# A change to a kernel

A Trainium2 kernel in raw Bass. Each change is traced through the code before it is run; then its result is given, and at the end why.

## The inputs

From the reference program:

~~~python
D_MODEL = 1024
BATCH = 1
SEQ = 512
DEPTH = 1
GRID_W = 64
MEM_LEN = 256
HEAD_DIM = 64
N_Q_HEADS = D_MODEL // HEAD_DIM
N_KV_HEADS = 4
GQA_GROUP = N_Q_HEADS // N_KV_HEADS
Q_WIDTH = N_Q_HEADS * HEAD_DIM
KV_WIDTH = N_KV_HEADS * HEAD_DIM
N_FOURIER_GROUPS = 4
FOURIER_GROUP_DIM = 128
FOURIER_WIDTH = N_FOURIER_GROUPS * FOURIER_GROUP_DIM
IN_WIDTH = Q_WIDTH + 2 * KV_WIDTH + FOURIER_WIDTH + 2 * D_MODEL
ROPE_AXIS_DIM = HEAD_DIM // 2
ROPE_THETA = 10000.0
Q_BLOCK = 128
N_CROSS_HEADS = 4
CROSS_HEAD_DIM = 64
CROSS_WIDTH = N_CROSS_HEADS * CROSS_HEAD_DIM
D_FF = 2816
RMS_EPS = 1e-6
kernel_name = "hybrid_fnet_axial_gqa_macaron_encoder"
_drawn_inputs = setup_inputs
def setup_inputs(seed: int = 0) -> dict:
    key = jax.random.key(seed)
    ks = iter(jax.random.split(key, 32))
    f32 = jnp.float32
    def dense(shape):
        return jax.random.normal(next(ks), (DEPTH,) + shape, f32) * (shape[0] ** -0.5)
    def gain(shape):
        return 1.0 + 0.1 * jax.random.normal(next(ks), shape, f32)
    return {
        "x": jax.random.normal(next(ks), (BATCH, SEQ, D_MODEL), f32),
        "mem": jax.random.normal(next(ks), (BATCH, MEM_LEN, D_MODEL), f32),
        "g_ffn1": gain((DEPTH, D_MODEL)),
        "w1_gate": dense((D_MODEL, D_FF)),
        "w1_up": dense((D_MODEL, D_FF)),
        "w1_down": dense((D_FF, D_MODEL)),
        "g_mix": gain((DEPTH, D_MODEL)),
        "w_in": dense((D_MODEL, IN_WIDTH)),
        "q_gain": gain((DEPTH, HEAD_DIM)),
        "k_gain": gain((DEPTH, HEAD_DIM)),
        "w_fourier_branch": dense((FOURIER_WIDTH, D_MODEL)),
        "w_attn_branch": dense((Q_WIDTH, D_MODEL)),
        "w_out": dense((D_MODEL, D_MODEL)),
        "g_cross": gain((DEPTH, D_MODEL)),
        "g_mem": gain((DEPTH, D_MODEL)),
        "w_cq": dense((D_MODEL, CROSS_WIDTH)),
        "w_ck": dense((D_MODEL, CROSS_WIDTH)),
        "w_cv": dense((D_MODEL, CROSS_WIDTH)),
        "w_co": dense((CROSS_WIDTH, D_MODEL)),
        "g_ffn2": gain((DEPTH, D_MODEL)),
        "w2_gate": dense((D_MODEL, D_FF)),
        "w2_up": dense((D_MODEL, D_FF)),
        "w2_down": dense((D_FF, D_MODEL)),
        "g_final": gain((D_MODEL,)),
    }
def setup_inputs(seed=0):
    import zlib
    import numpy as np
    out = dict(_drawn_inputs(seed))
    spreads = {}
    factors = {'q_gain': 8.0, 'k_gain': 8.0, 'g_cross': 5.5, 'g_mem': 3.931, 'g_ffn2': 5.153}
    for name, (base, spread) in spreads.items():
        noise = np.random.default_rng([zlib.crc32(name.encode()), seed]).standard_normal(out[name].shape)
        drawn = base * np.exp(spread * noise) if base else spread * noise
        out[name] = __import__('jax').numpy.asarray(drawn.astype(out[name].dtype))
    for name, factor in factors.items():
        out[name] = (out[name] * factor).astype(out[name].dtype)
    return out
~~~

## The kernel

This version passes the check below. Parts that the changes do not touch are left out, as marked.

~~~python
from contextlib import ExitStack
import numpy as np
import concourse.bass as bass
from concourse import mybir
ACT = mybir.ActivationFunctionType
ALU = mybir.AluOpType
AX = mybir.AxisListType
F32 = mybir.dt.float32
F32R = mybir.dt.float32r
P = 128
TOKENS = 512
D_MODEL = 1024
D_TILES = D_MODEL // P
MEM_LEN = 256
HEAD_DIM = 64
N_HEADS = 16
N_KV = 4
N_CROSS = 4
# ... lines 19 to 21 left out
PAIRS = D_TILES // 2
GROUPS = 4
EPS = 1e-6
# ... lines 25 to 27 left out
CHUNK = D_TILES * COLS
# ... lines 29 to 33 left out
C_IN = C_DOWN1 + 4 * PAIRS
# ... lines 35 to 43 left out
def encoder_block(nc, xT, memT, stream, gains, head_gains, rope, channel_dft, identity, outT):
    with ExitStack() as ctx:
        base = -(-nc.sbuf_base // 32) * 32
        def at(name, shape, kib, dt=F32):
            return nc.alloc_sbuf_tensor_at(name, shape, dt, offset=base + int(kib * KIB))
# ... lines 49 to 58 left out
        SM = 68
# ... lines 60 to 64 left out
        head_gain = at("head_gain", [P, 8], SM + 2.75)
        ch_raw = at("ch_raw", [P, 2 * P], SM + 3)
        ch_hi = at("ch_hi", [P, 2 * P], SM + 4, F32R)
        ch_lo = at("ch_lo", [P, 2 * P], SM + 5, F32R)
        row_max = at("row_max", [P, 2, 4], SM + 6)
        T = SM + 6.25
        newton = at("newton", [P, TOKENS], T + 2)
        neg_half = at("neg_half", [P, TOKENS], T + 4)
# ... lines 73 to 76 left out
        up_t = at("up_t", [P, 2, TOKENS], T + 8)
        V = T + 12
        x_hi = at("x_hi", [P, D_TILES, TOKENS], V, F32R)
        x_lo = at("x_lo", [P, D_TILES, TOKENS], V + 16, F32R)
        ff_hi = at("ff_hi", [P, FF_TILES, TOKENS], V + 32, F32R)
        ff_lo = at("ff_lo", [P, FF_TILES, TOKENS], V + 76, F32R)
        kq = at("kq", [P, 10, TOKENS], V + 32)
        v_t = at("v_t", [P, 2, TOKENS], V + 52)
# ... lines 85 to 91 stand in the diff
        hsq_hi = at("hsq_hi", [P, 2, TOKENS], V + 104, F32R)
        hsq_lo = at("hsq_lo", [P, 2, TOKENS], V + 108, F32R)
        hneg_half = at("hneg_half", [P, 2, TOKENS], V + 112)
        hrsq = at("hrsq", [P, 2, TOKENS], V + 116)
# ... lines 96 to 122 stand in the diff
            v_shape = [P, keys // P, 3 * HEAD_DIM]
            v_kib = keys // P * 0.75
# ... lines 125 to 141 stand in the diff
        final_t = at("final_t", [P, D_TILES, TOKENS], V)
        ps_a, ps_b, ps_c, ps_d = (psum(f"ps_{c}") for c in "abcd")
        stat = ps_d[:, 1, :]
        x_loaded = [sem(f"x_loaded{i}") for i in range(PAIRS)]
        gains_loaded = sem("gains_loaded")
        consts_loaded = sem("consts_loaded")
        rope_loaded = sem("rope_loaded")
        mem_loaded = sem("mem_loaded")
        first_half = {step: sem(f"first_half_{step}") for step in ("loaded", "hi", "lo")}
        stored = sem("stored")
        consts_set = sem("consts_set")
        ch_hi_made, ch_lo_made = sem("ch_hi_made"), sem("ch_lo_made")
# ... lines 154 to 156 left out
        chunk_used = sem("chunk_used")
        FREE = 1
        def sems(tag, *steps):
            return {step: sem(f"{tag}_{step}") for step in steps}
        norm_sems = sems("norm", "h_new0", "h_new1", "tile0", "x_hi", "squared", "x_lo", "summed", "stat",
# ... lines 162 to 164 left out
        class Norm:
            def __init__(self, earlier, earlier_updates, earlier_tile0):
                self.before = {step: norm_adds.get(step, 1) * earlier for step in norm_sems}
# ... lines 168 to 171 left out
            def at(self, step, value):
                return norm_sems[step], value + self.before[step]
        norms = {"ffn1": Norm(0, 0, 0), "mix": Norm(1, 0, 0), "cross": Norm(2, 1, 1), "ffn2": Norm(3, 2, 2),
# ... lines 175 to 177 left out
        pr = sems("proj", "out", "v_turned", "v_tok", "y_full", "y_hi", "f_hi", "f_lo", "a_full",
                  "a_hi", "a_lo")
        hd = sems("head", "sq", "sq_hi", "sq_lo", "stat", "neg_half", "root", "y_sq", "t_mul", "factor",
                  "scaled", "shuffled", "mul", "roped")
        mm = sems("mem", "squared", "sum", "stat", "neg_half", "root", "newton", "factor", "normed", "hi", "lo")
# ... lines 183 to 191 left out
        def convert_hi(act, b, q, cols=CHUNK, first=False):
            act.wait_ge(raw_loaded[b], 16 * q + 16)
            if not first:
                act.wait_ge(chunk_used, 2 * q + b - 1)
            nc.scalar.activation(w_hi[b][:, 0:cols], raw[b][:, 0:cols], ACT.Copy).then_inc(w_hi_made, 1)
        def convert_lo(dve, b, q, cols=CHUNK):
            dve.wait_ge(w_hi_made, 2 * q + b + 1)
            nc.vector.tensor_tensor(w_lo[b][:, 0:cols], raw[b][:, 0:cols],
                                    w_hi[b][:, 0:cols].bitcast(F32), ALU.subtract).then_inc(w_lo_made, 1)
# ... lines 201 to 210 left out
        pipes = (ps_a, ps_b)
        y_pipes = (ps_c, ps_d, ps_a, ps_b)
        dft_pipes = (ps_c, ps_b)
        co_banks = [ps[:, m, :] for ps in (ps_a, ps_b, ps_c, ps_d) for m in range(2)]
        class Attention:
# ... lines 216 to 220 left out
                self.s = sems(tag, "consts", "k_hi", "k_all", "v_hi", "v_all", "q_hi", "q_hi2", "q_lo", "s_full",
                              "row_max", "diag", "shift", "shift_in", "st_full", "p", "p_hi0", "p_hi1", "p_lo", "pv",
                              "log_denom", "inv_denom", "o")
            def kv(self, i):
                return self.buffers[i // self.per_kv % len(self.buffers)]
            def half(self, i):
                return slice(HEAD_DIM * (i % 2), HEAD_DIM * (i % 2) + HEAD_DIM)
        main = Attention("main", N_HEADS, TOKENS, kq[:, 2:10, :], kq[:, 2:10, :], kq[:, 0:2, :], v_tok[:, :, :],
                         kv_main, N_HEADS // N_KV, p_main)
        cross = Attention("crossatt", N_CROSS, MEM_LEN, cross_q[:, :, :], cross_o[:, :, :], cross_k[:, :, :],
                          cross_v[:, :, :], kv_cross, 1, p_cross)
        LOW, HIGH = slice(0, HEAD_DIM), slice(HEAD_DIM, P)
# ... lines 233 to 240 left out
        def _(sp):
# ... lines 242 to 255 left out
            half = CHUNK // 2
            sp.dma_start(raw[0][:, 0:half], stream[0, :, 0:half]).then_inc(first_half["loaded"], 16)
            for p in range(PAIRS):
                sp.dma_start(h[:, 2 * p:2 * p + 2, :], xT[:, 2 * p:2 * p + 2, :]).then_inc(x_loaded[p], 16)
                if p == 1:
                    sp.dma_start(raw[0][:, half:], stream[0, :, half:]).then_inc(raw_loaded[0], 16)
# ... lines 262 to 269 left out
            sp.wait_ge(chunk_used, C_BRANCH + 4 * (PAIRS - 1) + 1)
            sp.dma_start(mem[:, :, :], memT).then_inc(mem_loaded, 16)
# ... lines 272 to 275 left out
            for ready, first_tile, end in ((out_ready, 0, 2), (out_ready, 2, 4), (pool_out, DVE_TILES, 7),
                                           (out_ready, 4, DVE_TILES), (pool_out, 7, D_TILES)):
                sp.wait_ge(ready, end - (DVE_TILES if ready is pool_out else 0))
                sp.dma_start(outT[:, first_tile:end, :], final_t[:, first_tile:end, :]).then_inc(stored, 16)
# ... lines 280 to 294 stand in the diff
                    .then_inc(hd["mul"], 1)
                nc.gpsimd.tensor_tensor(rotated[:, :, :], normed[:, :, :], wide(rope_cos[:, :]), ALU.mult)\
                    .then_inc(hd["mul"], 1)
# ... lines 298 to 307 stand in the diff
                for i in range(at_.heads):
                    for j in range(at_.pairs):
                        two = slice(2 * j, 2 * j + 2)
                        pool.wait_ge(at_.s[f"p_hi{j}"], i + 1)
                        minus(p_lo[i % 2][:, two, :], at_.p_raw[:, two, :], p_hi[i % 2][:, two, :])\
                            .then_inc(at_.s["p_lo"], 1)
                    g = i // 4 + 1
                    if at_ is main and g < N_KV and i % 4 in (0, 2):
                        k1, k2, v1, v2 = at_.buffers[g % 2]
                        pool.wait_ge(at_.s["p_lo"], 2 * i + 2)
                        if i % 4 == 0:
                            pool.wait_ge(at_.s["k_hi"], 3 * (g + 1))
                            minus(k1[HIGH, :], at_.k_tiles[at_.half(g), g // 2, :], k1[at_.half(g), :])\
                                .then_inc(at_.s["k_all"], 1)
                            pool.wait_ge(at_.s["k_all"], g + 1)
                        else:
                            pool.wait_ge(at_.s["v_hi"], 2 * (g + 1))
                            values = at_.v_rows[:, :, HEAD_DIM * g:HEAD_DIM * (g + 1)]
# ... lines 326 to 335 stand in the diff
                pool.wait_ge(*n.at("squared", d + 1))
                pool.wait_ge(*n.at("summed", d + 1))
                nc.gpsimd.tensor_tensor(square_sum[:, :], square_sum[:, :], squares[d % 2][:, :], ALU.add)\
                    .then_inc(n["summed"], 1)
            pool.wait_ge(*norms["final"].at("factor", 1))
            pool.wait_ge(gained, D_TILES - DVE_TILES)
            for d in range(DVE_TILES, D_TILES):
                nc.gpsimd.tensor_tensor(final_t[:, d, :], final_t[:, d, :], row_factor[:, :], ALU.mult)\
                    .then_inc(pool_out, 1)
        @block.scalar
        def _(act):
            def copy(out, in_, scale=1.0):
                return nc.scalar.activation(out, in_, ACT.Copy, scale=scale)
            def high(n, gain_row, d, ready):
                act.wait_ge(*ready)
                copy(x_hi[:, d, :], h[:, d, :], gain[:, gain_row, d:d + 1]).then_inc(n["x_hi"], 1)
            def square(n, d, m, ready):
                act.wait_ge(*ready)
                act.wait_ge(*n.at("summed", d))
                nc.scalar.activation(squares[m][:, :], h[:, d, :], ACT.Square).then_inc(n["squared"], 1)
# ... lines 356 to 359 left out
            def inverse_root(out, neg_half_mean):
                return nc.scalar.activation(out, neg_half_mean, ACT.Abs_reciprocal_sqrt, scale=-2.0)
            def root(n, then=None):
                act.preload_act_table(ACT.Abs_reciprocal_sqrt)
                act.wait_ge(*n.at("neg_half", 1))
                inverse_root(rsq[:, :], neg_half[:, :]).then_inc(n["root"], 1)
                if then is not None:
                    act.preload_act_table(then)
# ... lines 368 to 392 left out
            act.dma_start(head_gain[:, :], head_gains).then_inc(consts_loaded, 16)
            act.dma_start(ident[:, :], identity).then_inc(consts_loaded, 16)
            act.dma_start(ch_raw[:, :], channel_dft).then_inc(consts_loaded, 16)
# ... lines 396 to 398 left out
            for d in range(D_TILES):
                if d == 0:
                    act.wait_ge(first_half["loaded"], 16)
                    copy(w_hi[0][:, 0:CHUNK // 2], raw[0][:, 0:CHUNK // 2]).then_inc(first_half["hi"], 1)
                if d == 4:
                    act.wait_ge(raw_loaded[0], 16)
                    copy(w_hi[0][:, CHUNK // 2:], raw[0][:, CHUNK // 2:]).then_inc(w_hi_made, 1)
                high(n, 0, d, (x_loaded[d // 2], 16))
            for d in range(D_TILES):
                if d == 0:
# ... lines 409 to 457 stand in the diff
                if g >= len(at_.buffers):
                    act.wait_ge(at_.s["st_full"], at_.pairs * at_.per_kv * (g - 1))
                copy(k1[LOW, :], source).then_inc(at_.s["k_hi"], 1)
                copy(k1[HIGH, :], source).then_inc(at_.s["k_hi"], 1)
                copy(k2[LOW, :], source).then_inc(at_.s["k_hi"], 1)
            def v_high(at_, g):
                k1, k2, v1, v2 = at_.buffers[g % len(at_.buffers)]
                values = at_.v_rows[:, :, HEAD_DIM * g:HEAD_DIM * (g + 1)]
                if g >= len(at_.buffers):
                    act.wait_ge(at_.s["pv"], at_.per_kv * (g - 1))
                copy(v1[:, :, LOW], values).then_inc(at_.s["v_hi"], 1)
                copy(v1[:, :, 2 * HEAD_DIM:], values).then_inc(at_.s["v_hi"], 1)
            def q_high(at_, i):
                source = at_.q_tiles[at_.half(i), i // 2, :]
                if i >= 4:
                    act.wait_ge(at_.s["st_full"], at_.pairs * (i - 3))
                copy(q1[i % 4][LOW, :], source).then_inc(at_.s["q_hi"], 1)
            def shift_in(at_, i):
                act.wait_ge(at_.s["shift"], i + 1)
                copy(q2[i % 4][HIGH, :], shift_bank[HIGH, :]).then_inc(at_.s["shift_in"], 1)
# ... lines 478 to 485 left out
            def second_high(at_, i):
                if at_.pairs == 2:
# ... lines 488 to 490 left out
                    copy(p_hi[i % 2][:, 2:4, :], at_.p_raw[:, 2:4, :]).then_inc(at_.s["p_hi1"], 1)
            def invert(at_, i):
                e = at_.half(i)
                act.wait_ge(at_.s["pv"], i + 1)
# ... lines 495 to 500 stand in the diff
                        invert(at_, i - 2)
                    exponentials(at_, i)
                    if i + 1 < at_.heads:
                        shift_in(at_, i + 1)
                    second_high(at_, i)
                    if i + 3 < at_.heads:
                        q_high(at_, i + 3)
# ... lines 508 to 512 left out
                    if at_ is main and i == N_HEADS - 3:
                        convert_hi(act, 1, C_BRANCH // 2)
                for i in (at_.heads - 2, at_.heads - 1):
                    before[i]()
                    invert(at_, i)
            act.preload_act_table_set("natural_log_exp_and_others")
            for tt in range(4):
# ... lines 520 to 533 stand in the diff
            def split_x(tiles):
                act.wait_ge(main.s["pv"], N_HEADS - (tiles[0] == 0))
                for k in tiles:
                    copy(x_hi[:, k, :], h[:, k, :], gain[:, 1, k:k + 1]).then_inc(br["x_hi"], 1)
            attention(main, {N_HEADS - 2: lambda: None, N_HEADS - 1: lambda: split_x(range(4))})
            split_x(range(4, D_TILES))
            convert_hi(act, 0, C_BRANCH // 2 + 1)
            act.preload_act_table(ACT.Sigmoid)
            act.wait_ge(main.s["o"], N_HEADS)
            for half in range(2):
                s = slice(4 * half, 4 * half + 4)
                copy(o_hi[:, s, :], main.out_tiles[:, s, :]).then_inc(br["o_hi"], 1)
            def branch(m, last):
                q = C_BRANCH // 2 + 2 * m
                act.wait_ge(br["gf_out"], m + 1 + FREE)
                nc.scalar.activation(gf_t[:, :, :], gf_t[:, :, :], ACT.Sigmoid).then_inc(br["sig_f"], 1)
                convert_hi(act, 1, q + 1)
                act.wait_ge(br["ga_out"], m + 1 + FREE)
                nc.scalar.activation(ga_t[:, :, :], ga_t[:, :, :], ACT.Sigmoid).then_inc(br["sig_a"], 1)
                convert_hi(act, 0, q + 2, CHUNK if last else BRANCH_K[0] * COLS)
                if last:
                    act.wait_ge(mem_loaded, 16)
                    nc.scalar.activation(mem_sq[:, :, :], mem[:, :, :], ACT.Square).then_inc(mm["squared"], 1)
# ... lines 557 to 559 left out
                copy(m_hi[:, bass.ds(2 * m, 2), :], merged_t[:, :, :]).then_inc(br["m_hi"], 1)
# ... lines 561 to 608 left out
        def _(dve):
            def tt(out, a, b, op):
                return nc.vector.tensor_tensor(out, a, b, op)
            def minus(out, a, hi):
                return tt(out, a, hi.bitcast(F32), ALU.subtract)
# ... lines 614 to 641 left out
            def factor(n):
                dve.wait_ge(*n.at("stat", 1))
                half_mean(neg_half[:, :], stat, D_MODEL).then_inc(n["neg_half"], 1)
                dve.wait_ge(*n.at("neg_half", 1))
                refine(row_factor[:, :], rsq[:, :], neg_half[:, :], newton[:, :], n["root"], n["newton"],
                       n["factor"], n.before["root"])
            rf = wide(row_factor[:, :])
# ... lines 649 to 663 left out
            def down(n, gain_row, c0, p, last, end):
# ... lines 665 to 669 left out
                dve.wait_ge(chunk_used, c0 + 4 * p + 4)
# ... lines 671 to 689 left out
            half = CHUNK // 2
            for d in range(D_TILES):
                if d == 0:
                    dve.wait_ge(first_half["hi"], 1)
                    minus(w_lo[0][:, 0:half], raw[0][:, 0:half], w_hi[0][:, 0:half]).then_inc(first_half["lo"], 1)
                if d == 4:
                    dve.wait_ge(w_hi_made, 1)
                    minus(w_lo[0][:, half:], raw[0][:, half:], w_hi[0][:, half:]).then_inc(w_lo_made, 1)
                low(n, 0, d)
            for d in range(D_TILES):
                if d == 0:
# ... lines 701 to 762 stand in the diff
                dve.wait_ge(at_.s["k_hi"], 3 * (g + 1))
                minus(k1[HIGH, :], at_.k_tiles[e, g // 2, :], k1[e, :]).then_inc(at_.s["k_all"], 1)
            def v_low(at_, g):
                k1, k2, v1, v2 = at_.buffers[g % len(at_.buffers)]
                dve.wait_ge(at_.s["v_hi"], 2 * (g + 1))
                values = at_.v_rows[:, :, HEAD_DIM * g:HEAD_DIM * (g + 1)]
                minus(v2[:, :, LOW], values, v1[:, :, LOW]).then_inc(at_.s["v_all"], 1)
                minus(v2[:, :, 2 * HEAD_DIM:], values, v1[:, :, LOW]).then_inc(at_.s["v_all"], 1)
            def q_high(at_, i):
                if i >= 4:
                    dve.wait_ge(at_.s["st_full"], at_.pairs * (i - 3))
                nc.vector.tensor_copy(q1[i % 4][HIGH, :], at_.q_tiles[at_.half(i), i // 2, :])\
                    .then_inc(at_.s["q_hi2"], 1)
            def q_low(at_, i):
                dve.wait_ge(at_.s["q_hi"], i + 1)
                dve.wait_ge(at_.s["q_hi2"], i + 1)
                e = at_.half(i)
                minus(q2[i % 4][LOW, :], at_.q_tiles[e, i // 2, :], q1[i % 4][e, :]).then_inc(at_.s["q_lo"], 1)
            def row_maxima(at_, i, j):
                tiles, bank = score_tiles(at_, j)
                dve.wait_ge(at_.s["s_full"], at_.steps * i + j + 1)
                nc.vector.tensor_reduce(row_max[:, i % 2, tiles[0]:tiles[-1] + 1], bank, AX.X, ALU.max)\
                    .then_inc(at_.s["row_max"], 1)
            def diagonal(at_, i):
                dve.wait_ge(at_.s["row_max"], at_.steps * (i + 1))
                if i >= 1:
                    dve.wait_ge(at_.s["shift"], i)
                nc.vector.scalar_tensor_tensor(diag[:, :, :], wide(ident[:, :], 4), -1.0,
                                               row_max[:, i % 2, :].unsqueeze(2).to_broadcast([P, 4, P]),
                                               ALU.mult, ALU.mult).then_inc(at_.s["diag"], 1)
            def probabilities(at_, i):
                if i >= 2:
                    dve.wait_ge(at_.s["pv"], i - 1)
                dve.wait_ge(at_.s["p"], at_.pairs * i + 1)
                nc.vector.tensor_copy(p_hi[i % 2][:, 0:2, :], at_.p_raw[:, 0:2, :]).then_inc(at_.s["p_hi0"], 1)
            def normalize(at_, i):
# ... lines 799 to 804 stand in the diff
                    if later:
                        row_maxima(at_, i + 2, 0)
                    if i >= 2:
                        normalize(at_, i - 2)
                    probabilities(at_, i)
                    if later and at_.steps == 2:
                        row_maxima(at_, i + 2, 1)
                    if i + 3 < at_.heads:
                        q_high(at_, i + 3)
                    if later:
                        diagonal(at_, i + 2)
                    if i + 3 < at_.heads:
                        q_low(at_, i + 3)
                    if at_ is main and i == N_HEADS - 3:
                        convert_lo(dve, 1, C_BRANCH // 2)
                    if at_ is cross and i == 1:
                        convert_lo(dve, 1, C_CK // 2 + 1)
# ... lines 822 to 842 stand in the diff
                s = slice(2 * half, 2 * half + 2)
                minus(a_lo[:, s, :], dft_pipes[half][:, :, :], a_hi[:, s, :]).then_inc(pr["a_lo"], 1)
            def split_x(tiles):
                for k in tiles:
                    dve.wait_ge(br["x_hi"], k + 1)
                    nc.vector.scalar_tensor_tensor(x_lo[:, k, :], h[:, k, :], gain[:, 1, k:k + 1],
                                                   x_hi[:, k, :].bitcast(F32), ALU.mult, ALU.subtract)\
# ... lines 850 to 853 left out
            for half in range(2):
                s = slice(4 * half, 4 * half + 4)
                dve.wait_ge(br["o_hi"], half + 1)
                minus(o_lo[:, s, :], main.out_tiles[:, s, :], o_hi[:, s, :]).then_inc(br["o_lo"], 1)
            def branch(m, last):
                q = C_BRANCH // 2 + 2 * m
                dve.wait_ge(chunk_used, 2 * q + 2)
                tt(gf_t[:, :, :], ps_b[:, :, :], rf, ALU.mult).then_inc(br["gf_out"], 1)
                convert_lo(dve, 1, q + 1)
                dve.wait_ge(br["sig_f"], m + 1)
                tt(gf_t[:, :, :], ps_a[:, :, :], gf_t[:, :, :], ALU.mult).then_inc(br["yf"], 1)
                dve.wait_ge(chunk_used, 2 * q + 3)
                tt(ga_t[:, :, :], ps_d[:, :, :], rf, ALU.mult).then_inc(br["ga_out"], 1)
# ... lines 867 to 870 left out
                dve.wait_ge(chunk_used, 2 * q + 4)
                tt(ga_t[:, :, :], ps_c[:, :, :], ga_t[:, :, :], ALU.mult).then_inc(br["ya"], 1)
                dve.wait_ge(br["yf"], m + 1 + FREE)
                dve.wait_ge(br["ya"], m + 1 + FREE)
                tt(merged_t[:, :, :], gf_t[:, :, :], ga_t[:, :, :], ALU.add).then_inc(br["merged"], 1)
# ... lines 876 to 955 left out
        def _(pe):
            def sum_rows(n):
                pe.wait_ge(*n.at("summed", D_TILES + 1))
                nc.tensor.matmul(stat, ones[:, :], square_sum[:, :], start=True, stop=True).then_inc(n["stat"], 1)
# ... lines 960 to 1036 left out
            def scores(at_, i, j):
                k1, k2, v1, v2 = at_.kv(i)
                if j == 0:
                    pe.wait_ge(at_.s["k_all"], i // at_.per_kv + 1)
                    pe.wait_ge(at_.s["q_hi"], i + 1)
                    pe.wait_ge(at_.s["q_hi2"], i + 1)
                if at_.steps * i + j >= 1:
                    pe.wait_ge(at_.s["row_max"], at_.steps * i + j)
                tiles, bank = score_tiles(at_, j)
                for t, qt in enumerate(tiles):
                    last = nc.tensor.matmul(bank[:, t, :], q1[i % 4][:, qt * P:(qt + 1) * P], k1[:, :],
                                            start=True, stop=True)
                last.then_inc(at_.s["s_full"], 1)
            def shift(at_, i):
                pe.wait_ge(at_.s["diag"], i + 1)
                if i >= 1:
                    pe.wait_ge(at_.s["shift_in"], i)
                nc.tensor.matmul(shift_bank, pick[:, :], diag[:, :, :], start=True, stop=True)\
                    .then_inc(at_.s["shift"], 1)
            def turned_scores(at_, i):
                k1, k2, v1, v2 = at_.kv(i)
# ... lines 1058 to 1070 left out
            def values(at_, i, j):
                k1, k2, v1, v2 = at_.kv(i)
# ... lines 1073 to 1083 left out
            def attention(at_, before_last):
                pe.wait_ge(at_.s["consts"], 4 * len(at_.buffers))
# ... lines 1086 to 1100 left out
            pe.wait_ge(ch_lo_made, 1)
            pe.wait_ge(hd["neg_half"], 5 + FREE)
            for g0 in (0, 2):
                pe.wait_ge(pr["f_lo"], g0 // 2 + 1)
                for tt_ in range(4):
                    if y_pipes[tt_] is ps_b:
                        pe.wait_ge(pr["out"], 8)
                    for g in (g0, g0 + 1):
                        last = product(y_pipes[tt_][:, g // 2, (g % 2) * COLS:(g % 2 + 1) * COLS],
                                       part((f_hi, f_lo), g, slice(tt_ * P, (tt_ + 1) * P)), (ch_hi[:, :], ch_lo[:, :]),
# ... lines 1111 to 1121 stand in the diff
                    for tt_ in range(4):
                        if i == 0:
                            pe.wait_ge(pr["out"], 9 + tt_ if g < 2 else 12)
                        s = slice(tt_ * TOKENS, (tt_ + 1) * TOKENS)
                        last = product(dft_pipes[g // 2][:, g % 2, :],
                                       part((y_hi, y_lo), tt_, slice(g * COLS + i * P, g * COLS + (i + 1) * P)),
                                       (w_hi[i][:, s], w_lo[i][:, s]), i == 0 and tt_ == 0, i == 1 and tt_ == 3)
                    if g == GROUPS - 1 and i == 0:
                        last.then_inc(chunk_used, 1)
                    if i == 1 and g % 2 == 1:
                        last.then_inc(pr["a_full"], 1)
                    if (i, g) in between:
                        between[i, g]()
            pe.drain().then_inc(chunk_used, 1)
            def first_fourier_branch():
                pe.wait_ge(main.s["row_max"], 2 * N_HEADS)
                fourier_branch(C_BRANCH)
            def fourier_branch(c):
# ... lines 1140 to 1143 left out
                last.then_inc(chunk_used, 1)
            attention(main, first_fourier_branch)
            def branch(m, last_turn):
                c = C_BRANCH + 4 * m
                pe.wait_ge(w_lo_made, c + 2)
                pe.wait_ge(br["gf_out"], m + FREE)
# ... lines 1150 to 1153 left out
                last.then_inc(chunk_used, 1)
# ... lines 1155 to 1306 left out
~~~

## The check

Each version is built for the chip and then run in the instruction-level simulator with its race detector on. The run must end, and the outputs must be finite and agree with the reference within bounds. A version can fail by a data race, a semaphore race, a deadlock, NaN or inf, wrong values, a read of memory that it has not written, or a refusal by the build. The simulator fills memory that was never written with NaN and refuses most reads of bytes that still belong to an earlier tile.

## Change 1, to the kernel above

~~~diff
--- before.py
+++ after.py
@@ -85,7 +85,7 @@
         f_t = at("f_t", [P, GROUPS, TOKENS], V + 56)
         f_lo = at("f_lo", [P, GROUPS, TOKENS], V + 56, F32R)
         f_hi = at("f_hi", [P, GROUPS, TOKENS], V + 64, F32R)
-        v_tok = at("v_tok", [P, 4, N_KV * HEAD_DIM], V + 88)
+        v_tok = at("v_tok", [P, 4, N_KV * HEAD_DIM], V + 82)
         rope_cos = at("rope_cos", [P, TOKENS], V + 96)
         rope_sin = at("rope_sin", [P, TOKENS], V + 98)
         hsq = at("hsq", [P, 2, TOKENS], V + 100)
@@ -96,27 +96,27 @@
         hnewton = at("hnewton", [P, 2, TOKENS], T)
         shuffled = at("shuffled", [P, 2, TOKENS], T + 4)
         rotated = at("rotated", [P, 2, TOKENS], T + 8)
-        normed = at("normed", [P, 2, TOKENS], V + 92)
-        mem = at("mem", [P, D_TILES, MEM_LEN], V + 72)
-        mem_sq = at("mem_sq", [P, D_TILES, MEM_LEN], V + 80)
-        mem_hi = at("mem_hi", [P, D_TILES, MEM_LEN], V + 56, F32R)
-        mem_lo = at("mem_lo", [P, D_TILES, MEM_LEN], V + 64, F32R)
-        msum = at("msum", [P, MEM_LEN], V + 48)
-        mneg_half = at("mneg_half", [P, MEM_LEN], V + 49)
-        mrsq = at("mrsq", [P, MEM_LEN], V + 50)
-        mnewton = at("mnewton", [P, MEM_LEN], V + 51)
-        cross_k = at("cross_k", [P, 2, MEM_LEN], V + 88)
-        cross_v = at("cross_v", [P, 2, MEM_LEN], V + 90)
+        normed = at("normed", [P, 2, TOKENS], V + 86)
+        mem = at("mem", [P, D_TILES, MEM_LEN], V + 96)
+        mem_sq = at("mem_sq", [P, D_TILES, MEM_LEN], V + 64)
+        mem_hi = at("mem_hi", [P, D_TILES, MEM_LEN], V + 72, F32R)
+        mem_lo = at("mem_lo", [P, D_TILES, MEM_LEN], V + 80, F32R)
+        msum = at("msum", [P, MEM_LEN], V + 92)
+        mneg_half = at("mneg_half", [P, MEM_LEN], V + 93)
+        mrsq = at("mrsq", [P, MEM_LEN], V + 94)
+        mnewton = at("mnewton", [P, MEM_LEN], V + 95)
+        cross_k = at("cross_k", [P, 2, MEM_LEN], V + 60)
+        cross_v = at("cross_v", [P, 2, MEM_LEN], V + 62)
         y_hi = at("y_hi", [P, 4, 2 * TOKENS], V, F32R)
         y_lo = at("y_lo", [P, 4, 2 * TOKENS], V + 16, F32R)
-        a_hi = at("a_hi", [P, GROUPS, TOKENS], V + 72, F32R)
-        a_lo = at("a_lo", [P, GROUPS, TOKENS], V + 80, F32R)
+        a_hi = at("a_hi", [P, GROUPS, TOKENS], V + 96, F32R)
+        a_lo = at("a_lo", [P, GROUPS, TOKENS], V + 64, F32R)
         p_hi = [at(f"p_hi{b}", [P, 4, TOKENS], V + 8 * b, F32R) for b in range(2)]
         p_lo = [at(f"p_lo{b}", [P, 4, TOKENS], V + 16 + 8 * b, F32R) for b in range(2)]
         p_main = at("p_main", [P, 4, TOKENS], V + 56)
         p_cross = at("p_cross", [P, 2, TOKENS], V + 72)
         diag = at("diag", [P, 4, P], T + 6, F32R)
-        q_at = (V + 52, V + 92, V + 116, T)
+        q_at = (V + 52, V + 90, V + 114, T)
         q1 = [at(f"q1_{b}", [P, TOKENS], q_at[b], F32R) for b in range(4)]
         q2 = [at(f"q2_{b}", [P, TOKENS], q_at[b] + 2, F32R) for b in range(4)]
         def kv_buffer(tag, kib, keys):
@@ -125,17 +125,17 @@
             return (at(f"k1_{tag}", [P, keys], kib, F32R), at(f"k2_{tag}", [P, keys], kib + keys / 256, F32R),
                     at(f"v_hi_{tag}", v_shape, kib + keys / 128, F32R),
                     at(f"v_lo_{tag}", v_shape, kib + keys / 128 + v_kib, F32R))
-        kv_main = [kv_buffer(f"m{b}", V + 96 + 10 * b, TOKENS) for b in range(2)]
-        kv_cross = [kv_buffer(f"c{b}", V + 96 + 5 * b, MEM_LEN) for b in range(N_CROSS)]
+        kv_main = [kv_buffer(f"m{b}", V + 72 + 32 * b, TOKENS) for b in range(2)]
+        kv_cross = [kv_buffer(f"c{b}", V + 94 + 5 * b, MEM_LEN) for b in range(N_CROSS)]
         denom = at("denom", [P, TOKENS], T + 4)
         cross_q = at("cross_q", [P, 2, TOKENS], V + 32)
         cross_o = at("cross_o", [P, 2, TOKENS], V + 36)
         co_hi = at("co_hi", [P, 2, TOKENS], V + 80, F32R)
         co_lo = at("co_lo", [P, 2, TOKENS], V + 84, F32R)
-        o_hi = at("o_hi", [P, D_TILES, TOKENS], V + 56, F32R)
-        o_lo = at("o_lo", [P, D_TILES, TOKENS], V + 88, F32R)
+        o_hi = at("o_hi", [P, D_TILES, TOKENS], V + 72, F32R)
+        o_lo = at("o_lo", [P, D_TILES, TOKENS], V + 104, F32R)
         m_hi = at("m_hi", [P, D_TILES, TOKENS], V + 32, F32R)
-        m_lo = at("m_lo", [P, D_TILES, TOKENS], V + 104, F32R)
+        m_lo = at("m_lo", [P, D_TILES, TOKENS], V + 48, F32R)
         gf_t = at("gf_t", [P, 2, TOKENS], T)
         ga_t = at("ga_t", [P, 2, TOKENS], T + 4)
         merged_t = at("merged_t", [P, 2, TOKENS], T + 8)
@@ -280,15 +280,20 @@
             sp.wait_ge(stored, 5 * 16)
         @block.gpsimd
         def _(pool):
-            def fill_all(semaphore, fills):
+            def fill_all(semaphore, fills, before=0):
                 for n, (out, value) in enumerate(fills):
-                    if n:
-                        pool.wait_ge(semaphore, n)
+                    if before + n:
+                        pool.wait_ge(semaphore, before + n)
                     nc.gpsimd.memset(out.bitcast(F32), value).then_inc(semaphore, 1)
             fill_all(consts_set, [(head_ones[:, :], 0.0), (pick[:, :], 0.0),
                                   (ones[:, :], 1.0), (head_ones[LOW, LOW], 1.0), (head_ones[HIGH, HIGH], 1.0),
                                   (pick[:, 64:96], 1.0)])
+            def constants(at_, buffers, before=0):
+                fill_all(at_.s["consts"], [fill for k1, k2, v1, v2 in buffers for fill in (
+                    (k2[HIGH, :], 0.0), (k2[64:65, :], 1.0),
+                    (v1[:, :, HIGH], 1.0), (v2[:, :, HIGH], 0.0))], before)
             pool.wait_ge(rope_loaded, 32)
+            constants(main, kv_main[:1])
             with pool.Fori(0, 5) as s:
                 pool.wait_ge(hd["shuffled"], s + 1)
                 nc.gpsimd.tensor_tensor(shuffled[:, :, :], shuffled[:, :, :], wide(rope_sin[:, :]), ALU.mult)\
@@ -298,10 +303,6 @@
                 wait_apart(pool, hd["mul"], 2 * s + 2)
                 nc.gpsimd.tensor_tensor(kq[:, bass.ds(2 * s, 2), :], shuffled[:, :, :], rotated[:, :, :], ALU.add)\
                     .then_inc(hd["roped"], 1)
-            def constants(at_):
-                fill_all(at_.s["consts"], [fill for k1, k2, v1, v2 in at_.buffers for fill in (
-                    (k2[HIGH, :], 0.0), (k2[64:65, :], 1.0),
-                    (v1[:, :, HIGH], 1.0), (v2[:, :, HIGH], 0.0))])
             def minus(out, a, hi):
                 return nc.gpsimd.tensor_tensor(out, a, hi.bitcast(F32), ALU.subtract)
             def low_parts(at_):
@@ -326,10 +327,11 @@
                             minus(v2[:, :, LOW], values, v1[:, :, LOW]).then_inc(at_.s["v_all"], 1)
                             minus(v2[:, :, 2 * HEAD_DIM:], values, v1[:, :, LOW]).then_inc(at_.s["v_all"], 1)
             pool.wait_ge(hd["roped"], 5)
-            constants(main)
+            constants(main, kv_main[1:], 4)
             low_parts(main)
             pool.wait_ge(chunk_used, C_OUT + PAIRS)
-            constants(cross)
+            pool.wait_ge(mm["lo"], D_TILES)
+            constants(cross, kv_cross)
             low_parts(cross)
             n = norms["ffn2"]
             for d in range(D_TILES):
@@ -409,49 +411,6 @@
                     convert_hi(act, 1, 0, first=True)
                 square(n, d, d % 2, (x_loaded[d // 2], 16))
             ffn("ffn1", "mix", C_FFN1, 1, False)
-            act.wait_ge(chunk_used, C_IN)
-            act.dma_start(rope_cos[:, :], rope[0]).then_inc(rope_loaded, 16)
-            act.dma_start(rope_sin[:, :], rope[1]).then_inc(rope_loaded, 16)
-            root(norms["mix"])
-            def square_heads(s):
-                act.wait_ge(pr["out"], s + 1 if s == 0 else s + 2)
-                if s >= 1:
-                    act.wait_ge(hd["stat"], s)
-                nc.scalar.activation(hsq[:, :, :], kq[:, 2 * s:2 * s + 2, :], ACT.Square).then_inc(hd["sq"], 1)
-                act.wait_ge(hd["sq"], s + 1)
-                copy(hsq_hi[:, :, :], hsq[:, :, :]).then_inc(hd["sq_hi"], 1)
-            def head_root(s):
-                act.wait_ge(hd["stat"], s + 1)
-                if s >= 1:
-                    act.wait_ge(hd["t_mul"], s)
-                nc.scalar.activation(hneg_half[:, :, :], ps_c[:, :, :], ACT.Copy, bias=-0.5 * EPS,
-                                     scale=-0.5 / HEAD_DIM).then_inc(hd["neg_half"], 1)
-                act.wait_ge(hd["neg_half"], s + 1 + FREE)
-                if s >= 1:
-                    act.wait_ge(hd["scaled"], s)
-                inverse_root(hrsq[:, :, :], hneg_half[:, :, :]).then_inc(hd["root"], 1)
-                act.wait_ge(hd["root"], s + 1)
-                nc.scalar.activation(hnewton[:, :, :], hrsq[:, :, :], ACT.Square).then_inc(hd["y_sq"], 1)
-            q0 = C_IN // 2
-            act.wait_ge(consts_loaded, 48)
-            copy(ch_hi[:, :], ch_raw[:, :]).then_inc(ch_hi_made, 1)
-            convert_hi(act, 0, q0 + 1)
-            square_heads(0)
-            convert_hi(act, 1, q0 + 1)
-            for u in range(2, 6):
-                convert_hi(act, u % 2, q0 + u // 2 + 1)
-                square_heads(u - 1)
-                if u == 2:
-                    act.wait_ge(pr["v_turned"], 1)
-                    copy(v_tok[:, :, :].rearrange("p a b -> p (a b)"),
-                         ps_d[:, :, :].rearrange("p a b -> p (a b)")).then_inc(pr["v_tok"], 1)
-                head_root(u - 2)
-            convert_hi(act, 0, q0 + 4)
-            act.wait_ge(pr["out"], 7)
-            copy(f_hi[:, 0:2, :], f_t[:, 0:2, :]).then_inc(pr["f_hi"], 1)
-            head_root(4)
-            act.wait_ge(pr["out"], 8)
-            copy(f_hi[:, 2:4, :], f_t[:, 2:4, :]).then_inc(pr["f_hi"], 1)
             def k_high(at_, g):
                 k1, k2, v1, v2 = at_.buffers[g % len(at_.buffers)]
                 source = at_.k_tiles[at_.half(g), g // 2, :]
@@ -495,6 +454,54 @@
                 nc.scalar.activation(denom[e, :], pv_bank[at_.half(i + 1), :], ACT.Ln).then_inc(at_.s["log_denom"], 1)
                 act.wait_ge(at_.s["log_denom"], i + 1)
                 nc.scalar.activation(denom[e, :], denom[e, :], ACT.Exp, scale=-1.0).then_inc(at_.s["inv_denom"], 1)
+            act.wait_ge(chunk_used, C_IN)
+            act.dma_start(rope_cos[:, :], rope[0]).then_inc(rope_loaded, 16)
+            act.dma_start(rope_sin[:, :], rope[1]).then_inc(rope_loaded, 16)
+            root(norms["mix"])
+            def square_heads(s):
+                act.wait_ge(pr["out"], s + 1 if s == 0 else s + 2)
+                if s >= 1:
+                    act.wait_ge(hd["stat"], s)
+                nc.scalar.activation(hsq[:, :, :], kq[:, 2 * s:2 * s + 2, :], ACT.Square).then_inc(hd["sq"], 1)
+                act.wait_ge(hd["sq"], s + 1)
+                copy(hsq_hi[:, :, :], hsq[:, :, :]).then_inc(hd["sq_hi"], 1)
+            def head_root(s):
+                act.wait_ge(hd["stat"], s + 1)
+                if s >= 1:
+                    act.wait_ge(hd["t_mul"], s)
+                nc.scalar.activation(hneg_half[:, :, :], ps_c[:, :, :], ACT.Copy, bias=-0.5 * EPS,
+                                     scale=-0.5 / HEAD_DIM).then_inc(hd["neg_half"], 1)
+                act.wait_ge(hd["neg_half"], s + 1 + FREE)
+                if s >= 1:
+                    act.wait_ge(hd["scaled"], s)
+                inverse_root(hrsq[:, :, :], hneg_half[:, :, :]).then_inc(hd["root"], 1)
+                act.wait_ge(hd["root"], s + 1)
+                nc.scalar.activation(hnewton[:, :, :], hrsq[:, :, :], ACT.Square).then_inc(hd["y_sq"], 1)
+            q0 = C_IN // 2
+            act.wait_ge(consts_loaded, 48)
+            copy(ch_hi[:, :], ch_raw[:, :]).then_inc(ch_hi_made, 1)
+            convert_hi(act, 0, q0 + 1)
+            square_heads(0)
+            convert_hi(act, 1, q0 + 1)
+            for u in range(2, 6):
+                convert_hi(act, u % 2, q0 + u // 2 + 1)
+                square_heads(u - 1)
+                if u == 2:
+                    act.wait_ge(pr["v_turned"], 1)
+                    copy(v_tok[:, :, :].rearrange("p a b -> p (a b)"),
+                         ps_d[:, :, :].rearrange("p a b -> p (a b)")).then_inc(pr["v_tok"], 1)
+                head_root(u - 2)
+            convert_hi(act, 0, q0 + 4)
+            act.wait_ge(pr["out"], 7)
+            copy(f_hi[:, 0:2, :], f_t[:, 0:2, :]).then_inc(pr["f_hi"], 1)
+            head_root(4)
+            act.wait_ge(hd["roped"], 2)
+            k_high(main, 0)
+            q_high(main, 0)
+            q_high(main, 1)
+            v_high(main, 0)
+            act.wait_ge(pr["out"], 8)
+            copy(f_hi[:, 2:4, :], f_t[:, 2:4, :]).then_inc(pr["f_hi"], 1)
             def attention(at_, before):
                 for i in range(at_.heads):
                     if i >= 2:
@@ -520,14 +527,10 @@
                 act.wait_ge(pr["y_full"], tt + 1)
                 copy(y_hi[:, tt, :], y_pipes[tt].rearrange("p a b -> p (a b)")).then_inc(pr["y_hi"], 1)
             convert_hi(act, 1, q0 + 4)
+            shift_in(main, 0)
             act.wait_ge(hd["roped"], 5)
-            k_high(main, 0)
-            for i in range(3):
-                q_high(main, i)
-            act.wait_ge(pr["v_tok"], 1)
-            v_high(main, 0)
+            q_high(main, 2)
             convert_hi(act, 0, C_BRANCH // 2, BRANCH_K[0] * COLS)
-            shift_in(main, 0)
             for half in range(2):
                 act.wait_ge(pr["a_full"], half + 1)
                 copy(a_hi[:, 2 * half:2 * half + 2, :], dft_pipes[half][:, :, :]).then_inc(pr["a_hi"], 1)
@@ -701,62 +704,6 @@
                     convert_lo(dve, 1, 0)
                 add_squares(n, d, d % 2)
             ffn("ffn1", "mix", C_FFN1, 1, False)
-            q0 = C_IN // 2
-            dve.wait_ge(consts_loaded, 48)
-            factor(norms["mix"])
-            def project_out(u, b, out):
-                dve.wait_ge(chunk_used, C_IN + u + 1)
-                tt(out, pipes[b][:, :, :], rf, ALU.mult).then_inc(pr["out"], 1)
-            def square_low(s):
-                dve.wait_ge(hd["sq_hi"], s + 1)
-                minus(hsq_lo[:, :, :], hsq[:, :, :], hsq_hi[:, :, :]).then_inc(hd["sq_lo"], 1)
-            def y_low(tt_):
-                dve.wait_ge(pr["y_hi"], tt_ + 1)
-                minus(y_lo[:, tt_, :], y_pipes[tt_].rearrange("p a b -> p (a b)"), y_hi[:, tt_, :])\
-                    .then_inc(pr["out"], 1)
-            def f_low(half):
-                s = slice(2 * half, 2 * half + 2)
-                dve.wait_ge(pr["f_hi"], half + 1)
-                minus(f_lo[:, s, :], f_t[:, s, :], f_hi[:, s, :]).then_inc(pr["f_lo"], 1)
-            def norm_heads(s):
-                if s == 4:
-                    f_low(0)
-                    project_out(7, 1, f_t[:, 2:4, :])
-                dve.wait_ge(hd["neg_half"], s + 1 + FREE)
-                dve.wait_ge(hd["y_sq"], s + 1)
-                tt(hnewton[:, :, :], hnewton[:, :, :], hneg_half[:, :, :], ALU.mult).then_inc(hd["t_mul"], 1)
-                if s == 4:
-                    f_low(1)
-                    for tt_ in range(4):
-                        y_low(tt_)
-                dve.wait_ge(hd["t_mul"], s + 1)
-                nc.vector.scalar_tensor_tensor(hrsq[:, :, :], hnewton[:, :, :], 1.5, hrsq[:, :, :],
-                                               ALU.add, ALU.mult).then_inc(hd["factor"], 1)
-                dve.wait_ge(hd["factor"], s + 1)
-                if s >= 1:
-                    dve.wait_ge(hd["mul"], 2 * s)
-                nc.vector.scalar_tensor_tensor(normed[:, :, :], kq[:, 2 * s:2 * s + 2, :], head_gain[:, s:s + 1],
-                                               hrsq[:, :, :], ALU.mult, ALU.mult).then_inc(hd["scaled"], 1)
-                if s >= 1:
-                    dve.wait_ge(hd["roped"], s)
-                dve.wait_ge(hd["scaled"], s + 1)
-                nc.vector.stream_shuffle(shuffled[:, :, :], normed[:, :, :], [(i + 16) % 32 for i in range(32)])\
-                    .then_inc(hd["shuffled"], 1)
-            project_out(0, 0, kq[:, 0:2, :])
-            convert_lo(dve, 0, q0 + 1)
-            square_low(0)
-            dve.wait_ge(ch_hi_made, 1)
-            minus(ch_lo[:, :], ch_raw[:, :], ch_hi[:, :]).then_inc(ch_lo_made, 1)
-            project_out(1, 1, v_t[:, :, :])
-            convert_lo(dve, 1, q0 + 1)
-            for u in range(2, 6):
-                project_out(u, u % 2, kq[:, 2 * u - 2:2 * u, :])
-                convert_lo(dve, u % 2, q0 + u // 2 + 1)
-                square_low(u - 1)
-                norm_heads(u - 2)
-            project_out(6, 0, f_t[:, 0:2, :])
-            convert_lo(dve, 0, q0 + 4)
-            norm_heads(4)
             def k_low(at_, g):
                 k1, k2, v1, v2 = at_.buffers[g % len(at_.buffers)]
                 e = at_.half(g)
@@ -799,6 +746,72 @@
                 e = at_.half(i)
                 dve.wait_ge(at_.s["inv_denom"], i + 1)
                 tt(at_.out_tiles[e, i // 2, :], pv_bank[e, :], denom[e, :], ALU.mult).then_inc(at_.s["o"], 1)
+            q0 = C_IN // 2
+            dve.wait_ge(consts_loaded, 48)
+            factor(norms["mix"])
+            def project_out(u, b, out):
+                dve.wait_ge(chunk_used, C_IN + u + 1)
+                tt(out, pipes[b][:, :, :], rf, ALU.mult).then_inc(pr["out"], 1)
+            def square_low(s):
+                dve.wait_ge(hd["sq_hi"], s + 1)
+                minus(hsq_lo[:, :, :], hsq[:, :, :], hsq_hi[:, :, :]).then_inc(hd["sq_lo"], 1)
+            def y_low(tt_):
+                dve.wait_ge(pr["y_hi"], tt_ + 1)
+                minus(y_lo[:, tt_, :], y_pipes[tt_].rearrange("p a b -> p (a b)"), y_hi[:, tt_, :])\
+                    .then_inc(pr["out"], 1)
+            def f_low(half):
+                s = slice(2 * half, 2 * half + 2)
+                dve.wait_ge(pr["f_hi"], half + 1)
+                minus(f_lo[:, s, :], f_t[:, s, :], f_hi[:, s, :]).then_inc(pr["f_lo"], 1)
+            def norm_heads(s):
+                if s == 4:
+                    f_low(0)
+                    project_out(7, 1, f_t[:, 2:4, :])
+                    k_low(main, 0)
+                    q_high(main, 0)
+                dve.wait_ge(hd["neg_half"], s + 1 + FREE)
+                dve.wait_ge(hd["y_sq"], s + 1)
+                tt(hnewton[:, :, :], hnewton[:, :, :], hneg_half[:, :, :], ALU.mult).then_inc(hd["t_mul"], 1)
+                if s == 4:
+                    f_low(1)
+                    q_low(main, 0)
+                    for tt_ in range(4):
+                        y_low(tt_)
+                    q_high(main, 1)
+                    row_maxima(main, 0, 0)
+                dve.wait_ge(hd["t_mul"], s + 1)
+                nc.vector.scalar_tensor_tensor(hrsq[:, :, :], hnewton[:, :, :], 1.5, hrsq[:, :, :],
+                                               ALU.add, ALU.mult).then_inc(hd["factor"], 1)
+                if s == 4:
+                    row_maxima(main, 0, 1)
+                    diagonal(main, 0)
+                    convert_lo(dve, 1, q0 + 4)
+                    q_low(main, 1)
+                dve.wait_ge(hd["factor"], s + 1)
+                if s >= 1:
+                    dve.wait_ge(hd["mul"], 2 * s)
+                nc.vector.scalar_tensor_tensor(normed[:, :, :], kq[:, 2 * s:2 * s + 2, :], head_gain[:, s:s + 1],
+                                               hrsq[:, :, :], ALU.mult, ALU.mult).then_inc(hd["scaled"], 1)
+                if s >= 1:
+                    dve.wait_ge(hd["roped"], s)
+                dve.wait_ge(hd["scaled"], s + 1)
+                nc.vector.stream_shuffle(shuffled[:, :, :], normed[:, :, :], [(i + 16) % 32 for i in range(32)])\
+                    .then_inc(hd["shuffled"], 1)
+            project_out(0, 0, kq[:, 0:2, :])
+            convert_lo(dve, 0, q0 + 1)
+            square_low(0)
+            dve.wait_ge(ch_hi_made, 1)
+            minus(ch_lo[:, :], ch_raw[:, :], ch_hi[:, :]).then_inc(ch_lo_made, 1)
+            project_out(1, 1, v_t[:, :, :])
+            convert_lo(dve, 1, q0 + 1)
+            for u in range(2, 6):
+                project_out(u, u % 2, kq[:, 2 * u - 2:2 * u, :])
+                convert_lo(dve, u % 2, q0 + u // 2 + 1)
+                square_low(u - 1)
+                norm_heads(u - 2)
+            project_out(6, 0, f_t[:, 0:2, :])
+            convert_lo(dve, 0, q0 + 4)
+            norm_heads(4)
             def attention(at_, before):
                 for i in range(at_.heads):
                     later = i + 2 < at_.heads
@@ -822,21 +835,12 @@
                 for i in (at_.heads - 2, at_.heads - 1):
                     before[i]()
                     normalize(at_, i)
-            convert_lo(dve, 1, q0 + 4)
-            k_low(main, 0)
-            q_high(main, 0)
-            q_low(main, 0)
-            row_maxima(main, 0, 0)
-            row_maxima(main, 0, 1)
-            diagonal(main, 0)
-            q_high(main, 1)
-            q_low(main, 1)
             row_maxima(main, 1, 0)
+            v_low(main, 0)
+            row_maxima(main, 1, 1)
+            diagonal(main, 1)
             q_high(main, 2)
             q_low(main, 2)
-            row_maxima(main, 1, 1)
-            diagonal(main, 1)
-            v_low(main, 0)
             convert_lo(dve, 0, C_BRANCH // 2, BRANCH_K[0] * COLS)
             for half in range(2):
                 dve.wait_ge(pr["a_hi"], half + 1)
@@ -1111,11 +1115,11 @@
                                        True, True)
                     if g0 == 2:
                         last.then_inc(pr["y_full"], 1)
-            between = {(0, 3): lambda: scores(main, 0, 0),
-                       (1, 0): lambda: scores(main, 0, 1),
-                       (1, 1): lambda: shift(main, 0),
-                       (1, 2): lambda: scores(main, 1, 0),
-                       (1, 3): lambda: scores(main, 1, 1)}
+            between = {(0, 0): lambda: scores(main, 0, 0),
+                       (0, 1): lambda: scores(main, 0, 1),
+                       (0, 3): lambda: shift(main, 0),
+                       (1, 0): lambda: scores(main, 1, 0),
+                       (1, 2): lambda: scores(main, 1, 1)}
             for i in range(2):
                 pe.wait_ge(w_lo_made, C_DFT + i + 1)
                 for g in range(GROUPS):
~~~

### Trace

1. Hunks in order.
   - Hunks 1 to 3 move SBUF buffers: `v_tok` V+82, `normed` V+86, the `mem*` set with `msum`, `mneg_half`, `mrsq` and `mnewton`, `cross_k` and `cross_v`, `a_hi` V+96, `a_lo` V+64, `q_at`, `kv_main` V+72 and V+104, `kv_cross` V+94, `o_hi`, `o_lo`, `m_lo`.
   - Hunks 4 to 6 (gpsimd): `fill_all` takes `before`. The constants of `kv_main[0]` are set before the rope loop, those of `kv_main[1]` after `roped` 5, and cross waits `mm["lo"]`.
   - Hunks 7 to 9 (scalar): the head phase moves below the helpers. `k_high(0)`, `q_high(0)`, `q_high(1)` and `v_high(0)` now run between `head_root(4)` and the second `f_hi` copy. The `v_tok` wait is gone, and `shift_in(0)` comes before the `roped` 5 wait.
   - Hunks 10 to 12 (vector): `k_low`, `q_high`, `q_low`, `row_maxima(0,*)`, `diagonal(main, 0)` and `convert_lo(dve, 1, q0 + 4)` move into `norm_heads(4)`.
   - Hunk 13 (tensor): `between` starts the scores at (0,0) and the shift at (0,3).

2. Does each `kv_main` buffer fit? One buffer is 2+2+3+3 = 10 KiB. Buffer 0 covers V+72..82, between `f_hi` (ends V+72) and `v_tok` (V+82..86). `normed` is V+86..90 and q slot 1 is V+90..94. The early memsets land on old `ff_hi`/`ff_lo` bytes. They follow `pool.wait_ge(rope_loaded, 32)`, and the rope DMAs follow `act.wait_ge(chunk_used, C_IN)`, after the last down matmul of ffn1. Closed by that pair.

3. Buffer 1 covers V+104..114, over `hsq_hi`, `hsq_lo` and half of `hneg_half`. Its memsets wait `hd["roped"], 5`, which follows the last head's stat and scaling. With `before=4` the first fill waits 4, and the total of 8 matches `4 * len(at_.buffers)` on tensor. The early scores read only `k1`, so they need no constants.

4. q slot 0 (V+52..56) lies on `v_t`. Scalar waited `pr["v_turned"], 1` at u == 2, before `q_high(0)`. Vector writes after `k_low`, whose `k_hi` 3 wait carries that order. Slot 2 (V+114..118) lies on `hneg_half` and `hrsq`. Scalar writes it after `roped` 5, and vector after its own shuffle, with `t_mul` and `scaled` already waited.

5. Is `v_high(main, 0)` safe without the `v_tok` wait? Scalar wrote `v_tok` at u == 2 and later waited on its own `neg_half` and `root` increments, for example in `head_root(4)`. The Trainium skill's PSUM page calls the ScalarE queue strict FIFO and says an engine-attached update fires on completion. A later activation that has completed therefore puts the copy behind it.

6. Is `roped` 2 enough for the early copies? Step s writes `kq[2s:2s+2]`, so steps 0 and 1 give the k tiles and q tiles 0 and 1, which are heads 0 to 3. Vector also waited `roped` 3 inside `norm_heads(3)`. The sources are ready.

7. Is there a wait cycle?
   - After `project_out(7)`, vector waits `k_hi` 3. Scalar gives it after `head_root(4)`, which needs `t_mul` 4 and `scaled` 4, both done in `norm_heads(3)`. The tensor lines for the head stats are left out.
   - Scalar then makes `f_hi` 2. Vector does `f_low(1)`, and tensor forms the y products. `y_low` raises `pr["out"]` from 8 to 12.
   - Tensor at (0,0) has waited 12, so every y pipe has been read. `scores(0,0)` gives `s_full` 1 and vector gives `row_max` 1. `scores(0,1)` at (0,1) gives `s_full` 2, then vector gives `row_max` 2 and `diag` 1.
   - The shift at (0,3) waits `diag` 1, and chunk i = 1 waits the `convert_lo` that follows `diagonal`. Scalar's `convert_hi(1, q0+4)` precedes `shift_in(0)`. No cycle shows.

8. What does `diagonal(main, 0)` overwrite at its new place? The tile is `diag = at("diag", [P, 4, P], T + 6, F32R)`, 4·128·4 = 2048 bytes, T+6..T+8. The line `shuffled = at("shuffled", [P, 2, TOKENS], T + 4)` is 2·512·4 = 4096 bytes, T+4..T+8. The whole of `diag` is `shuffled[:, 1, :]`. The old code ran `diagonal(main, 0)` after `norm_heads(4)`. It followed the vector engine's last `stream_shuffle`, and its k and q inputs came from scalar copies issued after `roped` 5.

9. First side, s = 3 against the diagonal. `norm_heads(3)` wrote `shuffled` and raised `hd["shuffled"]` to 4. Pool's trip 3 multiplies `shuffled` by the sine in place and then reads it for the sum, giving `roped` 4.
   - Vector in `norm_heads(4)` waits `f_hi`, `chunk_used`, `k_hi`, `neg_half`, `y_sq`, `q_hi`, `q_hi2`, `y_hi`, `s_full`, `t_mul` and `row_max`, then writes `diag`.
   - Its wait `hd["roped"], s`, the value 4, stands below `diagonal`. Before it, only `roped` 3 has been waited on. Scalar's printed wait contributes 2.
   - Nothing printed orders pool's trip-3 accesses before the `diag` write. In time pool has probably finished, but no semaphore says so.

10. Second side, the diagonal against the s = 4 shuffle. After `diag` reaches 1, vector runs `convert_lo(dve, 1, q0 + 4)`, `q_low(main, 1)`, the `factor` 5 wait, `mul` 8, the scaling, `roped` 4 and `scaled` 5, then `nc.vector.stream_shuffle(shuffled[:, :, :], ...)`.
    - That overwrites T+6..T+8. Tensor reads `diag[:, :, :]` in `shift(main, 0)` at (0,3), after the g = 2 and g = 3 products.
    - Could one of those waits carry the shift? `w_hi_made` comes from scalar's `convert_hi(1, q0+4)`, whose `chunk_used` bound is C_IN+8, before the DFT chunk ends, and which is issued before `shift_in(0)`. `q_hi` 2 is older. `mul` 8 and `roped` 4 are pool's trip 3, which never waits for tensor.
    - The `shift` semaphore is first waited on by vector in `diagonal(main, 1)`, later. The matmul read and the shuffle write, and pool's in-place product after it, are unordered.

11. Can this be harmless? If the shuffle lands first, the shift matmul multiplies shuffled query data instead of the negated maxima, so head 0 would get wrong shifts. The bytes are written either way, so NaN or a never-written read is not the first sign. The conflict on the same bytes is present on any timing.

12. Remaining places. `a_hi` V+96..104 lies on the rope tables and `hsq`; scalar writes it after `roped` 5. `a_lo` lies on `f_hi`, whose products completed before `a_full`. `o_hi` (V+72..88) lies on buffer 0 and `v_tok`, and is written after `main.s["o"]` reaches 16. `o_lo` (V+104..120) is also late. `mem` at V+96 is loaded after a late `chunk_used`. The cross constants at V+94.. overlap `mnewton` and `mem`, and `mm["lo"], D_TILES` guards them. The lines for `mm` are left out.

13. Weighing. The deciding fault is the overlap of `diag` with `shuffled` while the rope pipeline still has a trip to run. It shows as an unordered pool access against the `diag` write and an unordered tensor read against the shuffle write. No hang, build rule or semaphore count fails earlier on the printed lines. Wrong values could follow from the same overlap, but the race detector should report the race first. The forecast is a data race.

Verdict before the run: it fails with a data race (chance of passing: 4 in 100).

### Result

The version failed with a data race.

~~~text
RaceCondition: Single-core race (core 0)
WRITE(diag_117) without proper synchronization with prior op READ(shuffled_94) which is Pool instruction #30, but this WRITE is only synchronized with Pool instructions through #26.
Prior Instruction I-480 :  PL TensorTensor out=[dt.float32@kq_80_set:R[Pool_tmp_485][[5120, 128], [1, 1024]]] in=[dt.float32@shuffled_94_set:[[1024, 128], [1, 1024]], dt.float32@rotated_95_set:[[1024, 128], [1, 1024]]] op=AluOpType.add  update:S[head_roped]++1
Current Instruction I-2028 : DVE TensorScalarPtr wait:S[main_row_max]>=2 out=[dt.float32r@diag_117_set:[[512, 128], [1, 512]]] in=[dt.float32@ident_58_set:[[128, 128], [0, 4], [1, 128]], -1, dt.float32@row_max_67_set:[[8, 128], [1, 4], [0, 128]]] op0=AluOpType.mult reverse0=False op1=AluOpType.mult reverse1=False apply_transpose=False is_tensor_scalar_addr=False is_scalar_tensor_tensor=True is_tensor_tensor_scan=False negate_second_output=False  update:S[main_diag]++1
~~~

## Trying a fix

Steps 8 to 10 found this fault: `diag_117` at T+6 lies on `shuffled_94`. Pool #30, I-480, is the trip's add reading `shuffled`; the write I-2028 is ordered only through #26. The repair must separate the tiles, which cures both sides and keeps the early shift.

~~~diff
--- before.py
+++ after.py
@@ -116,6 +116,6 @@
         p_main = at("p_main", [P, 4, TOKENS], V + 56)
         p_cross = at("p_cross", [P, 2, TOKENS], V + 72)
-        diag = at("diag", [P, 4, P], T + 6, F32R)
-        q_at = (V + 52, V + 90, V + 114, T)
+        diag = at("diag", [P, 4, P], V + 94, F32R)
+        q_at = (V + 52, V + 90, V + 116, T)
         q1 = [at(f"q1_{b}", [P, TOKENS], q_at[b], F32R) for b in range(4)]
         q2 = [at(f"q2_{b}", [P, TOKENS], q_at[b] + 2, F32R) for b in range(4)]
@@ -127,5 +127,5 @@
                     at(f"v_lo_{tag}", v_shape, kib + keys / 128 + v_kib, F32R))
         kv_main = [kv_buffer(f"m{b}", V + 72 + 32 * b, TOKENS) for b in range(2)]
-        kv_cross = [kv_buffer(f"c{b}", V + 94 + 5 * b, MEM_LEN) for b in range(N_CROSS)]
+        kv_cross = [kv_buffer(f"c{b}", V + 96 + 5 * b, MEM_LEN) for b in range(N_CROSS)]
         denom = at("denom", [P, TOKENS], T + 4)
         cross_q = at("cross_q", [P, 2, TOKENS], V + 32)
~~~

V+94..96 lies between q slot 1 and the rope tables, so neither the pool reads nor the last shuffle touches `diag`. In cross attention its buffers now fill V+96..116 and q slot 2 fills V+116..120, inside the old total. `mrsq` and `mnewton` share the two KiB between the attentions, likely ordered by their data chain. The risks are an overlap in an omitted line or an early PSUM race hidden by this one; a pass is more likely. Chance of passing: 80 in 100.

The patched version passed the check.

The pass bears out the separation of the two tiles. It does not test either of the two conflicts alone. The forecast's "likely ordered" rests on left-out `mm` lines: the run included them and the checker reported no conflict there, but the order cannot be read from the printed code. The patched version was not run on a chip. The patch cures the fault: no wait is added and the early shift stays. It gives up only the free gap at V+94..96 and the new places of q slot 2 and `kv_cross`. The forecast's "must separate the tiles" is too strong: a vector wait for `roped` 4 before the diagonal, one for `shift` 1 before the last shuffle, and one for `roped` 5 before `diagonal(main, 1)`, which writes the same bytes as pool's last trip, would order the accesses by the printed lines (not run).

## Why change 1 failed

The deciding rule, in the Trainium skill's architecture overview, is that engines run independently and unsynchronised access to the same memory is a real hazard. In the passing kernel `k_low` stood before the diagonal, and its `k_hi` wait came from scalar copies issued after `roped` 5. A chip is exposed in the failing version, though corruption depends on timing (not run).

The trace in hindsight. The cause was reached in steps 8 and 9, and the reported pair is the one in step 9. The second conflict, in step 10, follows from the code but is not in the message; the patched version lacks it because `diag` no longer shares bytes with `shuffled`. Steps 7 and 12 rested partly on left-out tensor and `mm` lines. The patched version's pass supports, under the checker only, the early `kv_main[0]` constants, the `v_tok` wait dropped in step 5 and the absence of a wait cycle. Whether the order in step 5 holds on a chip stays open.

To carry over. When an instruction is hoisted into an earlier phase, compute the byte range of its output against that phase's scratch buffers, and check at the new place that waits cover every earlier read and write of those bytes, and that the next writer of them waits for the readers of the hoisted output.
